# A change to a kernel

A Trainium2 kernel in Tile. Each change is traced through the code before it is run; then its result is given, and at the end why.

## The inputs

From the reference program:

~~~python
D_MODEL = 1024
BATCH = 1
SEQ = 1024
DEPTH = 1
CHUNK = 64
Q_BLOCK = 128
PLE_DIM = 256
EPS = 1e-6
ROPE_THETA = 500000.0
RET_HEADS = 8
RET_DK = 64
RET_DV = 64
RET_THETA = 10000.0
RET_W = RET_HEADS * RET_DV
DSA_HEADS = 8
DSA_HEAD_DIM = 64
DSA_ROPE = DSA_HEAD_DIM // 4
DSA_NOPE = DSA_HEAD_DIM - DSA_ROPE
DSA_LATENT = 128
DSA_VDIM = 64
DSA_W = DSA_HEADS * DSA_VDIM
TOPK_MAX = 256
IDX_HEADS = 8
IDX_DIM = 32
IDX_ROPE = IDX_DIM // 4
MIX_W = RET_W + DSA_W
IN_SPLITS = (RET_HEADS * RET_DK, RET_HEADS * RET_DK, RET_W, RET_W,
             DSA_HEADS * DSA_HEAD_DIM, DSA_LATENT, DSA_ROPE, DSA_W,
             IDX_HEADS * IDX_DIM, IDX_DIM, IDX_HEADS)
IN_WIDTH = sum(IN_SPLITS)
kernel_name = "hybrid_retention_dsa_block"
_first_inputs = setup_inputs
_narrow_inputs = setup_inputs
_drawn_inputs = setup_inputs
def setup_inputs(seed: int = 0) -> dict:
    key = jax.random.key(seed)
    ks = jax.random.split(key, 13)
    f32 = jnp.float32
    def normal(k, shape, scale):
        return jax.random.normal(k, shape, f32) * scale
    def gain(k, shape):
        return 1.0 + 0.01 * jax.random.normal(k, shape, f32)
    return {
        "x": normal(ks[0], (BATCH, SEQ, D_MODEL), 1.0),
        "p": normal(ks[1], (DEPTH, BATCH, SEQ, PLE_DIM), 1.0),
        "positions": jnp.arange(SEQ, dtype=jnp.int32),
        "norm_mix": gain(ks[2], (DEPTH, D_MODEL)),
        "w_in": normal(ks[3], (DEPTH, D_MODEL, IN_WIDTH), D_MODEL ** -0.5),
        "ret_norm": gain(ks[4], (DEPTH, RET_W)),
        "kv_norm": gain(ks[5], (DEPTH, DSA_LATENT)),
        "w_uk": normal(ks[6], (DEPTH, DSA_HEADS, DSA_NOPE, DSA_LATENT), DSA_NOPE ** -0.5),
        "w_uv": normal(ks[7], (DEPTH, DSA_HEADS, DSA_LATENT, DSA_VDIM), DSA_LATENT ** -0.5),
        "w_out": normal(ks[8], (DEPTH, MIX_W, D_MODEL), MIX_W ** -0.5),
        "norm_ple": gain(ks[9], (DEPTH, D_MODEL)),
        "w_ple_gate": normal(ks[10], (DEPTH, D_MODEL, D_MODEL), D_MODEL ** -0.5),
        "w_ple_proj": normal(ks[11], (DEPTH, PLE_DIM, D_MODEL), PLE_DIM ** -0.5),
        "norm_final": gain(ks[12], (D_MODEL,)),
    }
def setup_inputs(seed=0):
    import zlib
    import numpy as np
    out = dict(_first_inputs(seed))
    spreads = {}
    factors = {}
    for name, (base, spread) in spreads.items():
        noise = np.random.default_rng([zlib.crc32(name.encode()), seed]).standard_normal(out[name].shape)
        drawn = base * np.exp(spread * noise) if base else spread * noise
        out[name] = jnp.asarray(drawn.astype(out[name].dtype))
    for name, factor in factors.items():
        out[name] = (out[name] * factor).astype(out[name].dtype)
    return out
def setup_inputs(seed=0):
    out = dict(_narrow_inputs(seed))
    wider = {'norm_mix': 6.57, 'ret_norm': 12.0, 'kv_norm': 12.0, 'norm_ple': 12.0, 'norm_final': 6.5}
    for name, times in wider.items():
        mean = out[name].mean()
        out[name] = (mean + times * (out[name] - mean)).astype(out[name].dtype)
    return out
def setup_inputs(seed=0):
    import zlib
    import numpy as np
    out = dict(_drawn_inputs(seed))
    spreads = {}
    factors = {'kv_norm': 3.049, 'norm_ple': 2.753}
    for name, (base, spread) in spreads.items():
        noise = np.random.default_rng([zlib.crc32(name.encode()), seed]).standard_normal(out[name].shape)
        drawn = base * np.exp(spread * noise) if base else spread * noise
        out[name] = jnp.asarray(drawn.astype(out[name].dtype))
    for name, factor in factors.items():
        out[name] = (out[name] * factor).astype(out[name].dtype)
    return out
~~~

## The kernel

This version passes the check below. Parts that the changes do not touch are left out, as marked.

~~~python
import math
from contextlib import ExitStack
import numpy as np
import concourse.bass as bass
import concourse.tile as tile
from concourse import mybir
F32 = mybir.dt.float32
FR = mybir.dt.float32r
BF = mybir.dt.bfloat16
I32 = mybir.dt.int32
U16 = mybir.dt.uint16
AF = mybir.ActivationFunctionType
OP = mybir.AluOpType
AX = mybir.AxisListType
PSUM = bass.MemoryType.PSUM
DRAM = bass.MemoryType.DRAM
S = 1024
D = 1024
NT = 8
EPS = 1e-6
MAGIC = 12582912.0
def _cody():
    c1 = 6.28125
    r = 2.0 * math.pi - c1
    c2 = float((np.array([r], np.float32).view(np.uint32) & np.uint32(0xFFFF8000)).view(np.float32)[0])
    c3 = float(np.float32(r - c2))
    return c1, c2, c3
CODY = _cody()
PI_LO = float(np.nextafter(np.float32(math.pi), np.float32(0)))
O_RQ, O_RK, O_RV, O_RG, O_DQ, O_DC, O_DPE, O_DG, O_IQ, O_IK, O_IW = (
# ... lines 31 to 40 stand in the diff
OFF = [64 * i * (i + 1) for i in range(NT + 1)]
NSC = OFF[NT]
def consts():
    c = np.zeros((128, CN), np.float64)
    c[:, CI:CI + 128] = np.eye(128)
# ... lines 46 to 76 left out
    x2 = np.concatenate([(dq + 8 + np.arange(8)).ravel(), (iq + 4 + np.arange(4)).ravel(), np.full(8, -1),
                         O_DPE + 8 + np.arange(8), O_IK + 4 + np.arange(4), z])
# ... lines 79 to 81 left out
    blocks = []
# ... lines 83 to 95 left out
        w_uk=w_uk, w_uv=w_uv, w_out=w_out, norm_ple=norm_ple, w_ple_gate=w_ple_gate, w_ple_proj=w_ple_proj,
        norm_final=norm_final).items()}
    w = a["w_in"][0]
    p1, blocks = columns()
# ... lines 100 to 109 left out
    uk = a["w_uk"][0]
# ... lines 111 to 124 left out
def body(nc, tc, ap, dbg=None):
    with ExitStack() as ctx:
        _body(ctx, nc, tc, ap, dbg or {})
def _body(ctx, nc, tc, ap, dbg):
    V, A, G, T, Y = nc.vector, nc.scalar, nc.gpsimd, nc.tensor, nc.sync
    def f(t):
        return t.bitcast(F32)
    def pool(name, **kw):
        return tc.tile_pool(name=name, bufs=kw.pop("bufs", 1), reuse_waits="tile", **kw)
    def out_dbg(name, src):
        if name in dbg:
            Y.dma_start(dbg[name], src)
    def rows_to_all(src, n):
        return bass.AP(tensor=src.tensor, offset=src.offset, ap=[[0, 128], [1, n]])
    cpool = ctx.enter_context(pool("consts"))
    dram = ctx.enter_context(tc.tile_pool(name="dram", bufs=1, space=DRAM))
# ... lines 141 to 149 stand in the diff
    ones1 = cpool.tile([128, 1], F32, name="ones1")
    mhalf = cpool.tile([128, 16], F32, name="mhalf")
    ident = cst[:, CI:CI + 128]
    G.memset(mhalf, -0.5)
# ... lines 154 to 164 stand in the diff
        return psA.tile([128, S], F32, name="big", bufs=2)
    def nb():
        return psA.tile([128, 512], F32, name="nb", bufs=4)
    px = ctx.enter_context(ExitStack())
    xpool = px.enter_context(pool("xT", side="right"))
# ... lines 170 to 172 left out
    def load_w(src, b):
        n = 512 // b * b
        raw = wpool.tile([128, 512], F32, name="wraw", bufs=4)[:, :n].rearrange("p (a b) -> p a b", b=b)
        Y.dma_start(raw, src)
        hi = wpool.tile([128, 512], FR, name="whi", bufs=6)[:, :n].rearrange("p (a b) -> p a b", b=b)
        lo = wpool.tile([128, 512], FR, name="wlo", bufs=6)[:, :n].rearrange("p (a b) -> p a b", b=b)
        A.activation(hi, raw, AF.Copy)
        G.tensor_tensor(out=lo, in0=raw, in1=f(hi), op=OP.subtract)
        return hi, lo
# ... lines 182 to 187 stand in the diff
        return wk_.tile([128, 1024], dt, name=name, tag="wk")
    def split(src, name, lo_engine=None):
        hi, lo = wk(name + "h", FR), wk(name + "l", FR)
        A.activation(hi, src, AF.Copy)
        (lo_engine or G).tensor_tensor(out=lo, in0=src, in1=f(hi), op=OP.subtract)
        return hi, lo
# ... lines 194 to 197 left out
    def load_x(k):
        raw = p1p.tile([128, S], F32, name="xraw", bufs=4)
        A.dma_start(raw, ap["xT"][128 * k:128 * k + 128, :])
        g = vecs[:, k:k + 1]
        A.activation(xhi[k], raw, AF.Copy, scale=g)
        V.scalar_tensor_tensor(xlo[k], raw, g, f(xhi[k]), op0=OP.mult, op1=OP.subtract)
        if k == 0:
            A.activation(acc, raw, AF.Square)
        else:
            A.activation(raw, raw, AF.Square)
            V.tensor_tensor(out=acc, in0=acc, in1=raw, op=OP.add)
    w1 = []
    posi = p1p.tile([128, S], I32, name="posi")
    for k in range(NT):
# ... lines 212 to 220 stand in the diff
        hi, lo = w1[k]
        for blk in range(3):
            wh, wl = (t[:, 0, 128 * blk:128 * blk + 128] for t in (hi, lo))
            for h in range(2):
                sl = slice(512 * h, 512 * h + 512)
# ... lines 226 to 229 left out
    def t_block(b, outs):
        ws = [load_w(ap["w_t"][b, kg], 128) for kg in range(2)]
        for h in range(2):
            sl = slice(512 * h, 512 * h + 512)
            for k in range(NT):
                wh, wl = (t[:, k % 4] for t in ws[k // 4])
                T.matmul(outs[h], wh, xhi[k][:, sl], start=k == 0, stop=False)
                T.matmul(outs[h], wh, xlo[k][:, sl], start=False, stop=False)
                T.matmul(outs[h], wl, xhi[k][:, sl], start=False, stop=k == 7)
    def rsqrt(out, ssum, n, w):
        a = tiny.tile([128, 16], F32, name="rs_a")[:, :w]
        y = tiny.tile([128, 16], F32, name="rs_y")[:, :w]
        z = tiny.tile([128, 16], F32, name="rs_z")[:, :w]
        V.tensor_scalar(a, ssum, 1.0 / n, EPS, op0=OP.mult, op1=OP.add)
        G.tensor_tensor(out=y, in0=a, in1=mhalf[:, :w], op=OP.pow)
        V.tensor_tensor(out=z, in0=y, in1=y, op=OP.mult)
        V.tensor_tensor(out=z, in0=z, in1=a, op=OP.mult)
        V.tensor_scalar(z, z, -0.5, 1.5, op0=OP.mult, op1=OP.add)
        V.tensor_tensor(out=out, in0=y, in1=z, op=OP.mult)
    cosr = rpool.tile([128, S], F32, name="cosr")
    sinr = rpool.tile([128, S], F32, name="sinr")
# ... lines 251 to 255 left out
        ang, kk = cos_t, sin_t
# ... lines 257 to 262 left out
        A.activation(cos_t, ang, AF.Sin, scale=0.5)
# ... lines 264 to 287 left out
        V.tensor_tensor(out=t, in0=t, in1=rstd_b, op=OP.mult)
# ... lines 289 to 291 left out
    def two(t):
        return t.rearrange("p (x t) -> p x t", x=2)
    def rotate(pab, cos_t, sin_t, h):
        sl = slice(512 * h, 512 * h + 512)
        ma, mb, o = wk("ma"), wk("mb"), wk("o")
        p2, a2, b2 = two(pab), two(ma), two(mb)
        V.tensor_tensor(out=a2, in0=p2, in1=cos_t[:, None, sl].to_broadcast([128, 2, 512]), op=OP.mult)
        V.scalar_tensor_tensor(b2[:, 0], p2[:, 1], -1.0, sin_t[:, sl], op0=OP.mult, op1=OP.mult)
        V.tensor_tensor(out=b2[:, 1], in0=p2[:, 0], in1=sin_t[:, sl], op=OP.mult)
        return ma, mb, o
    def put_rows(dst, hi, lo, h, r0=0, r1=128):
        sl = slice(512 * h, 512 * h + 512)
        for n, t in enumerate((hi, lo)):
            Y.dma_start(dst[n, r0:r1, :, sl], two(f(t))[r0:r1])
    def put_plain(b, it):
        V.tensor_tensor(out=it, in0=it, in1=rstd_b, op=OP.mult)
        hi, lo = split(it, "i")
# ... lines 309 to 311 left out
    put_plain(0, it0)
    for h in range(2):
        sl = slice(512 * h, 512 * h + 512)
        ma, mb, o = rotate(P1[h], cosx, sinx, h)
        V.tensor_tensor(out=o, in0=ma, in1=mb, op=OP.add)
# ... lines 317 to 324 stand in the diff
    put_plain(1, it1)
    tables(cosr, sinr)
    for t in (cosr, sinr):
        V.tensor_tensor(out=t, in0=t, in1=rstd_b, op=OP.mult)
    p1.close()
    out_dbg("wi", wi)
    SL = {i: slice(OFF[i], OFF[i + 1]) for i in range(NT)}
    tk = ctx.enter_context(ExitStack())
# ... lines 333 to 343 left out
        tsl = slice(128 * i, 128 * i + 128)
# ... lines 345 to 350 left out
        dst = sc[:, so:so + w]
# ... lines 352 to 365 left out
    def n_chunk(c, func):
        ws = [load_w(ap["w_n"][c, kg], 256) for kg in range(4)]
        for tg in range(2):
            for a in range(4):
# ... lines 370 to 374 left out
                for k in range(NT):
                    wh, wl = (t[:, k % 2] for t in ws[k // 2])
                    T.matmul(pb[:, a % 2], xhi[k][:, tsl], wh, start=k == 0, stop=False)
                    T.matmul(pb[:, a % 2], xhi[k][:, tsl], wl, start=False, stop=False)
                    T.matmul(pb[:, a % 2], xlo[k][:, tsl], wh, start=False, stop=k == 7)
                A.activation(st[:, a % 2], pb[:, a % 2], func, scale=rstd[:, j:j + 1])
                if a % 2:
# ... lines 382 to 401 stand in the diff
    cr, cq = wk("cr"), wk("cq")
    for h in range(2):
        sl = slice(512 * h, 512 * h + 512)
        V.tensor_tensor(out=cr[:, sl], in0=pc[h], in1=rstd_b[:, sl], op=OP.mult)
    A.activation(cq, cr, AF.Square)
    pk = nb()
# ... lines 408 to 410 left out
    rsqrt(rkv, pk[:, :NT], 128, NT)
    rkv_b = wk("rkv_b")
    spread(rkv_b, rkv)
    ck = wk("ck")
    V.scalar_tensor_tensor(ck, cr, vecs[:, 16:17], rkv_b, op0=OP.mult, op1=OP.mult)
# ... lines 416 to 421 stand in the diff
        q = wk("q")
        for h in range(2):
            sl = slice(512 * h, 512 * h + 512)
            V.tensor_tensor(out=q[:, sl], in0=pq[h], in1=rstd_b[:, sl], op=OP.mult)
        hi, lo = split(q, "q")
# ... lines 427 to 432 left out
    tl = tb.bitcast(U16)
# ... lines 434 to 455 left out
        add = small("add", I32)
# ... lines 457 to 461 left out
        V.tensor_tensor(out=k2, in0=kth, in1=add, op=OP.bitwise_xor)
        kth = k2
    base = kth.bitcast(F32)
    ex = small("ex", I32, 1)
    sf = small("sf", F32, 1)
    V.tensor_scalar(ex, kth, 0x7F800000, None, op0=OP.bitwise_and)
    V.tensor_scalar(ex.bitcast(F32), ex.bitcast(F32), 2.0 ** -100, None, op0=OP.max)
    V.tensor_scalar(ex, ex, 0x7F800000, None, op0=OP.bitwise_xor)
# ... lines 470 to 480 left out
        add = small("ladd")
# ... lines 482 to 486 left out
        V.tensor_tensor(out=l2, in0=low, in1=add, op=OP.add)
# ... lines 488 to 491 left out
    V.tensor_tensor(out=kf_, in0=kth, in1=li, op=OP.bitwise_xor)
# ... lines 493 to 496 left out
    for n, i in enumerate(TI):
# ... lines 498 to 501 left out
        V.tensor_tensor_scan(cum, eq, eq, 0.0, op0=OP.add, op1=OP.max)
        V.scalar_tensor_tensor(eq, cum, need[:, n:n + 1], eq, op0=OP.is_le, op1=OP.mult)
        V.scalar_tensor_tensor(eq, sc[:, KS[i]], kf_[:, n:n + 1], eq, op0=OP.is_gt, op1=OP.add)
        V.tensor_scalar(bias[:, SL[i]], eq, 1.0e30, -1.0e30, op0=OP.mult, op1=OP.add)
    for i in range(2):
        G.memset(bias[:, SL[i]], 0.0)
# ... lines 508 to 513 stand in the diff
    psC = ps.enter_context(pool("psC", space=PSUM))
# ... lines 515 to 532 stand in the diff
            Y.dma_start(f(kst[h])[64:128], row(0, 64 + 32 * h))
# ... lines 534 to 547 stand in the diff
                o = 256 * cc
                for h in range(2):
# ... lines 550 to 755 stand in the diff
    tl2 = ctx.enter_context(ExitStack())
    wt_ = tl2.enter_context(pool("tailw"))
    tw_ = tl2.enter_context(pool("tail", bufs=2))
# ... lines 759 to 765 stand in the diff
        if col is None:
            A.activation(hi, raw, AF.Copy)
            G.tensor_tensor(out=lo, in0=raw, in1=f(hi), op=OP.subtract)
        else:
# ... lines 770 to 776 stand in the diff
        hi = tw_.tile([128, 8, 128], FR, name=name + "h", tag="tTh")
        lo = tw_.tile([128, 8, 128], FR, name=name + "l", tag="tTl")
        pt = psD.tile([128, 8, 128], F32, name="pt", tag="pp", bufs=4)
        for k in range(8):
            T.transpose(pt[:, k], src[:, 128 * k:128 * k + 128], ident)
        A.activation(hi, pt, AF.Copy)
        V.tensor_tensor(out=lo, in0=pt, in1=f(hi), op=OP.subtract)
        return hi, lo
    def gemm(hi, lo, ws, name):
        po = psD.tile([128, 1024], F32, name=name, tag="pp", bufs=4)
        n = len(ws)
        for k in range(n):
            wh, wl = ws[k]
            for m, (a, b) in enumerate(((hi[k], wh), (hi[k], wl), (lo[k], wh))):
                for nh in range(2):
                    sl = slice(512 * nh, 512 * nh + 512)
# ... lines 793 to 821 stand in the diff
        rsqrt(r1, s1, D, 1)
        V.scalar_tensor_tensor(xt, xt, r1, nf_b, op0=OP.mult, op1=OP.mult)
        Y.dma_start(ap["out"][128 * j:128 * j + 128, :], xt)
def kernel(**inputs):
# ... lines 826 to 837 left out
~~~

## The check

Each version is built for the chip and then run in the instruction-level simulator with its race detector on. The run must end, and the outputs must be finite and agree with the reference within bounds. A version can fail by a data race, a semaphore race, a deadlock, NaN or inf, wrong values, a read of memory that it has not written, or a refusal by the build. The simulator fills memory that was never written with NaN and refuses most reads of bytes that still belong to an earlier tile. Tile gives a tile its slot at its first write; tiles of one tag take their slots in the order in which the code first writes them, while other ready work may be reordered; a deadlock over slots is found when the kernel is built.

## Change 1, to the kernel above

~~~diff
--- before.py
+++ after.py
@@ -31,10 +31,10 @@
     0, 512, 1024, 1536, 2048, 2560, 2688, 2704, 3216, 3472, 3504)
 GAM = [1.0 - 2.0 ** (-5 - h) for h in range(8)]
 CI = 0
-CG = 128
+CV = CI + 128
+CG = CV + 16
 CM = CG + 512
-CV = CM + 1024
-CN = CV + 16
+CN = CM + 1024
 WK = 9
 TI = list(range(2, NT))
 N6 = len(TI)
@@ -141,9 +141,8 @@
     tiny = ctx.enter_context(pool("tiny", bufs=2))
     mid = ctx.enter_context(ExitStack())
     mpool = mid.enter_context(pool("mid"))
-    cst = cpool.tile([128, CN], F32, name="cst")
+    cst = cpool.tile([128, CG], F32, name="cst")
     vecs = cpool.tile([128, 17], F32, name="vecs")
-    retn_b = mpool.tile([128, 512], F32, name="retn_b")
     rstd = cpool.tile([128, NT], F32, name="rstd")
     wi = mpool.tile([128, NT, 8], F32, name="wi")
     bias = mpool.tile([128, NSC], BF, name="bias")
@@ -154,11 +153,12 @@
     V.memset(ones1, 1.0)
     d_x = dram.tile([2, 128, 2, S], F32, name="d_x")
     d_i = dram.tile([2, 256, S], F32, name="d_i")
-    d_kpe = dram.tile([8, 2, S], F32, name="d_kpe")
     d_q = dram.tile([2, 384, S], F32, name="d_q")
     d_r = [dram.tile([2, 128, 2, S], F32, name=f"d_r{g}") for g in range(4)]
     d_n = [dram.tile([4, 128, 2, 256], F32, name=f"d_n{c}") for c in range(6)]
-    d_mix = dram.tile([NT, 128, 1024], F32, name="d_mix")
+    d_mix = dram.tile([NT, 128, 512], F32, name="d_mix")
+    d_xa = dram.tile([NT, 128, 1024], F32, name="d_xa")
+    d_xb = dram.tile([NT, 128, 1024], F32, name="d_xb")
     ps = ctx.enter_context(ExitStack())
     psA = ps.enter_context(pool("psA", space=PSUM))
     def big():
@@ -182,6 +182,7 @@
     rt = ctx.enter_context(ExitStack())
     rpool = rt.enter_context(pool("rot"))
     rstd_b = rpool.tile([128, S], F32, name="rstd_b")
+    cg_t = rpool.tile([128, 512], F32, name="cg_t")
     wk_ = rt.enter_context(pool("work", bufs=WK))
     nsp = rt.enter_context(pool("gates", bufs=3))
     def wk(name, dt=F32):
@@ -212,9 +213,9 @@
         w1.append(load_w(ap["w_p1"][k][:, None], 384))
         load_x(k)
         if k == 1:
-            Y.dma_start(cst, ap["cst"])
+            Y.dma_start(cst, ap["cst"][:, :CG])
+            Y.dma_start(cg_t, ap["cst"][:, CG:CM])
             G.dma_start(posi, rows_to_all(ap["pos"], S))
-            G.dma_start(retn_b, rows_to_all(ap["ret_norm"], 512))
     P1 = [big(), big()]
     PI = [[nb(), nb()]]
     for k in range(NT):
@@ -317,8 +318,7 @@
         hi, lo = split(o, "x")
         put_rows(d_x, hi, lo, h, 64, 116)
         put_rows(d_x, hi, lo, h, 0, 64)
-        Y.dma_start(d_kpe[:, :, sl], two(o)[104:112])
-        pw = nb()
+        pw = big()
         for j in range(4):
             T.transpose(pw[:, 8 * j:8 * j + 8], two(o)[96:104, 0, 128 * j:128 * j + 128], ident[96:104, 96:104])
         V.tensor_scalar(wi[:, 4 * h:4 * h + 4].rearrange("p a b -> p (a b)"), pw[:, :32], 8.0 ** -0.5, None, op0=OP.mult)
@@ -382,20 +382,6 @@
                     Y.dma_start(d_n[c][j // 2], st)
     for c, func in ((2, AF.Silu), (3, AF.Silu), (0, AF.Copy), (1, AF.Copy)):
         n_chunk(c, func)
-    for g in range(4):
-        gam = cst[:, CG + 128 * g:CG + 128 * g + 128][:, None, :].to_broadcast([128, 8, 128])
-        cg, sg = wk("cg"), wk("sg")
-        for t, src in ((cg, cosr), (sg, sinr)):
-            V.tensor_tensor(out=t.rearrange("p (a b) -> p a b", b=128), in0=src.rearrange("p (a b) -> p a b", b=128),
-                            in1=gam, op=OP.mult)
-        pb = [big(), big()]
-        for x2 in range(2):
-            t_block(2 * g + x2, [pb[h][:, 512 * x2:512 * x2 + 512] for h in range(2)])
-        for h in range(2):
-            ma, mb, o = rotate(pb[h], cg, sg, h)
-            G.tensor_tensor(out=o, in0=ma, in1=mb, op=OP.add)
-            hi, lo = split(o, "r")
-            put_rows(d_r[g], hi, lo, h)
     d_c = dram.tile([2, 128, S], F32, name="d_c")
     pc = [nb(), nb()]
     t_block(8, pc)
@@ -416,6 +402,20 @@
     hi, lo = split(ck, "c")
     for n, t in enumerate((hi, lo)):
         Y.dma_start(d_c[n], f(t))
+    for g in range(4):
+        gam = cg_t[:, 128 * g:128 * g + 128][:, None, :].to_broadcast([128, 8, 128])
+        cg, sg = wk("cg"), wk("sg")
+        for t, src in ((cg, cosr), (sg, sinr)):
+            V.tensor_tensor(out=t.rearrange("p (a b) -> p a b", b=128), in0=src.rearrange("p (a b) -> p a b", b=128),
+                            in1=gam, op=OP.mult)
+        pb = [big(), big()]
+        for x2 in range(2):
+            t_block(2 * g + x2, [pb[h][:, 512 * x2:512 * x2 + 512] for h in range(2)])
+        for h in range(2):
+            ma, mb, o = rotate(pb[h], cg, sg, h)
+            G.tensor_tensor(out=o, in0=ma, in1=mb, op=OP.add)
+            hi, lo = split(o, "r")
+            put_rows(d_r[g], hi, lo, h)
     for b in range(3):
         pq = [nb(), nb()]
         t_block(9 + b, pq)
@@ -508,6 +508,8 @@
         G.memset(bias[0:64, SL[i].stop - 64:SL[i].stop], -1.0e30)
     tk.close()
     out_dbg("bias", bias)
+    tk.close()
+    out_dbg("bias", bias)
     rt.close()
     ps.close()
     px.close()
@@ -515,18 +517,26 @@
     def bank(name, bufs=1):
         return psC.tile([128, 512], F32, name=name, bufs=bufs)
     rp = ctx.enter_context(ExitStack())
-    rp_ = rp.enter_context(pool("ret", side="right"))
-    def retention(g):
-        qst = [rp_.tile([128, S], FR, name=f"qst{h}") for h in range(2)]
-        kst = [rp_.tile([128, S], FR, name=f"kst{h}") for h in range(2)]
-        kl = rp_.tile([128, S], FR, name="kl")
+    rk_ = rp.enter_context(pool("retc", side="right"))
+    rp_ = rp.enter_context(pool("ret", side="right", bufs=2))
+    cm_t = rk_.tile([128, 1024], F32, name="cm_t")
+    retn_b = rk_.tile([128, 512], F32, name="retn_b")
+    Y.dma_start(cm_t, ap["cst"][:, CM:CN])
+    G.dma_start(retn_b, rows_to_all(ap["ret_norm"], 512))
+    states = {}
+    def retention(g, hf):
+        ts = slice(512 * hf, 512 * hf + 512)
+        qst = [rp_.tile([128, 512], FR, name=f"qst{h}") for h in range(2)]
+        kst = [rp_.tile([128, 512], FR, name=f"kst{h}") for h in range(2)]
+        kl = rp_.tile([128, 512], FR, name="kl")
         def row(hl, r0):
-            return d_r[g][hl, r0:r0 + 32].rearrange("r x t -> (r x) t")
-        vr = rp_.tile([128, NT, 128], F32, name="vr", tag="vx")
-        gt = rp_.tile([128, NT, 128], F32, name="gt")
+            return d_r[g][hl, r0:r0 + 32, :, ts].rearrange("r x t -> (r x) t")
+        vr = rp_.tile([128, 4, 128], F32, name="vr")
+        gt = rp_.tile([128, 4, 128], F32, name="gt")
         for t, c in ((vr, 0), (gt, 2)):
-            for tg in range(4):
-                Y.dma_start(t[:, 2 * tg:2 * tg + 2], d_n[c + g // 2][tg, :, :, 128 * (g % 2):128 * (g % 2) + 128])
+            for a in range(2):
+                Y.dma_start(t[:, 2 * a:2 * a + 2],
+                            d_n[c + g // 2][2 * hf + a, :, :, 128 * (g % 2):128 * (g % 2) + 128])
         for h in range(2):
             a, b = (0, 64) if h == 0 else (64, 0)
             Y.dma_start(f(kst[h])[0:64], row(0, 64 + 32 * h))
@@ -534,14 +544,14 @@
             Y.dma_start(f(kl)[64 * h:64 * h + 64], row(1, 64 + 32 * h))
             Y.dma_start(f(qst[h])[a:a + 64], row(0, 32 * h))
             Y.dma_start(f(qst[h])[b:b + 64], row(1, 32 * h))
-        vt = rp_.tile([128, NT, 2, 2, 64], FR, name="vt")
+        vt = rp_.tile([128, 4, 2, 2, 64], FR, name="vt")
         vr2 = vr.rearrange("p j (h d) -> p (j h) d", h=2)
         vv = vt.rearrange("p j h l d -> p (j h) l d")
         A.activation(vv[:, :, 0], vr2, AF.Copy)
         G.tensor_tensor(out=vv[:, :, 1], in0=vr2, in1=f(vv[:, :, 0]), op=OP.subtract)
-        G.tensor_tensor(out=gt, in0=gt, in1=retn_b[:, None, 128 * g:128 * g + 128].to_broadcast([128, NT, 128]), op=OP.mult)
-        kn = rp_.tile([128, NT, 2, 128], FR, name="kn")
-        for c2 in range(4):
+        G.tensor_tensor(out=gt, in0=gt, in1=retn_b[:, None, 128 * g:128 * g + 128].to_broadcast([128, 4, 128]), op=OP.mult)
+        kn = rp_.tile([128, 4, 2, 128], FR, name="kn")
+        for c2 in range(2):
             pk = bank("ra")
             for cc in range(2):
                 tsl = slice(128 * (2 * c2 + cc), 128 * (2 * c2 + cc) + 128)
@@ -550,206 +560,284 @@
                     T.transpose(pk[:, o + 64 * h:o + 64 * h + 64], f(kst[h])[0:64, tsl], ident[0:64, 0:64])
                 T.transpose(pk[:, o + 128:o + 256], f(kl)[:, tsl], ident)
             A.activation(kn[:, 2 * c2:2 * c2 + 2].rearrange("p c l d -> p (c l d)"), pk, AF.Copy)
-        st = rp_.tile([128, NT, 64], F32, name="st")
+        if hf == 0:
+            states[g] = rp_.tile([128, NT, 64], F32, name="st")
+        st = states[g]
         gcol = cst[:, CV + 2 + g:CV + 3 + g]
-        for c0 in (0, 4):
-            pv = bank("rb")
-            for c in range(c0, min(c0 + 4, 7)):
-                o = pv[:, 128 * (c - c0):128 * (c - c0) + 128].rearrange("p (h d) -> p h d", h=2)
-                T.matmul(o, kn[:, c, 0], vt[:, c, :, 0], start=True, stop=False)
-                T.matmul(o, kn[:, c, 0], vt[:, c, :, 1], start=False, stop=False)
-                T.matmul(o, kn[:, c, 1], vt[:, c, :, 0], start=False, stop=True)
-                for h in range(2):
-                    r = slice(64 * h, 64 * h + 64)
-                    if c == 0:
-                        V.tensor_copy(st[r, 1], o[r, h])
-                    else:
-                        V.scalar_tensor_tensor(st[r, c + 1], st[r, c], gcol[r], o[r, h], op0=OP.mult, op1=OP.add)
-        sx = [rp_.tile([128, 2, 7, 64], FR, name=f"sx{h}") for h in range(2)]
+        pv = bank("rb")
+        for c in range(4 if hf == 0 else 3):
+            o = pv[:, 128 * c:128 * c + 128].rearrange("p (h d) -> p h d", h=2)
+            T.matmul(o, kn[:, c, 0], vt[:, c, :, 0], start=True, stop=False)
+            T.matmul(o, kn[:, c, 0], vt[:, c, :, 1], start=False, stop=False)
+            T.matmul(o, kn[:, c, 1], vt[:, c, :, 0], start=False, stop=True)
+            for h in range(2):
+                r = slice(64 * h, 64 * h + 64)
+                s1 = 4 * hf + c + 1
+                if s1 == 1:
+                    V.tensor_copy(st[r, 1], o[r, h])
+                else:
+                    V.scalar_tensor_tensor(st[r, s1], st[r, s1 - 1], gcol[r], o[r, h], op0=OP.mult, op1=OP.add)
+        sx = [rp_.tile([128, 2, 4, 64], FR, name=f"sx{h}") for h in range(2)]
+        cs = slice(1, 4) if hf == 0 else slice(0, 4)
+        ss = slice(1, 4) if hf == 0 else slice(4, 8)
         for h in range(2):
             r = slice(64 * h, 64 * h + 64)
+            o = slice(64 - 64 * h, 128 - 64 * h)
             x = sx[h]
-            A.activation(x[r, 0], st[r, 1:], AF.Copy, scale=gcol[r])
-            V.scalar_tensor_tensor(x[r, 1], st[r, 1:], gcol[r], f(x)[r, 0], op0=OP.mult, op1=OP.subtract)
-            Y.dma_start(f(x)[64 - 64 * h:128 - 64 * h], f(x)[r])
-        og = rp_.tile([128, NT, 2, 64], F32, name="og")
-        mk = cst[:, CM + 256 * g:CM + 256 * g + 256].rearrange("p (h t) -> p h t", h=2)
-        for c4 in range(2):
-            sh, sl_ = [], []
-            for h in range(2):
-                r = slice(64 * h, 64 * h + 64)
-                pm = bank("ra" if h == 0 else "rb").rearrange("p (c t) -> p c t", c=4)
-                for cc in range(4):
-                    tsl = slice(128 * (4 * c4 + cc), 128 * (4 * c4 + cc) + 128)
-                    T.matmul(pm[:, cc], kst[h][:, tsl], qst[h][:, tsl], start=True, stop=False)
-                    T.matmul(pm[:, cc], kl[r, tsl], qst[h][r, tsl], start=False, stop=True)
-                sm = rp_.tile([128, 4, 128], F32, name="sm", bufs=2)
-                sh.append(rp_.tile([128, 4, 128], FR, name=f"sh{h}"))
-                sl_.append(rp_.tile([128, 4, 128], FR, name=f"sl{h}"))
-                V.tensor_tensor(out=sm, in0=pm, in1=mk[:, h:h + 1].to_broadcast([128, 4, 128]), op=OP.mult)
-                A.activation(sh[h], sm, AF.Copy)
-                G.tensor_tensor(out=sl_[h], in0=sm, in1=f(sh[h]), op=OP.subtract)
-            for c2 in range(2):
-                po = bank("ra" if c2 == 0 else "rb").rearrange("p (c h l d) -> p c h l d", c=2, h=2, l=2)
-                for cc in range(2):
-                    ci = 2 * c2 + cc
-                    c = 4 * c4 + ci
-                    tsl = slice(128 * c, 128 * c + 128)
-                    for h in range(2):
-                        o = po[:, cc, h]
-                        T.matmul(o, sh[h][:, ci], vt[:, c, h], start=True, stop=False)
-                        if c:
-                            T.matmul(o, qst[h][:, tsl], sx[h][:, :, c - 1], start=False, stop=False)
-                        T.matmul(o[:, 0], sl_[h][:, ci], vt[:, c, h, 0], start=False, stop=True)
-                c = 4 * c4 + 2 * c2
-                V.tensor_reduce(og[:, c:c + 2].rearrange("p c h d -> p (c h) d"),
-                                po.rearrange("p c h l d -> p (c h) d l"), AX.X, OP.add)
+            A.activation(x[r, 0, cs], st[r, ss], AF.Copy, scale=gcol[r])
+            V.scalar_tensor_tensor(x[r, 1, cs], st[r, ss], gcol[r], f(x)[r, 0, cs], op0=OP.mult, op1=OP.subtract)
+            Y.dma_start(f(x)[o, :, cs], f(x)[r, :, cs])
+        og = rp_.tile([128, 4, 2, 64], F32, name="og")
+        mk = cm_t[:, 256 * g:256 * g + 256].rearrange("p (h t) -> p h t", h=2)
+        sh, sl_ = [], []
+        for h in range(2):
+            r = slice(64 * h, 64 * h + 64)
+            pm = bank("ra" if h == 0 else "rb").rearrange("p (c t) -> p c t", c=4)
+            for c in range(4):
+                tsl = slice(128 * c, 128 * c + 128)
+                T.matmul(pm[:, c], kst[h][:, tsl], qst[h][:, tsl], start=True, stop=False)
+                T.matmul(pm[:, c], kl[r, tsl], qst[h][r, tsl], start=False, stop=True)
+            sm = rp_.tile([128, 4, 128], F32, name="sm")
+            sh.append(rp_.tile([128, 4, 128], FR, name=f"sh{h}", bufs=1))
+            sl_.append(rp_.tile([128, 4, 128], FR, name=f"sl{h}", bufs=1))
+            V.tensor_tensor(out=sm, in0=pm, in1=mk[:, h:h + 1].to_broadcast([128, 4, 128]), op=OP.mult)
+            A.activation(sh[h], sm, AF.Copy)
+            G.tensor_tensor(out=sl_[h], in0=sm, in1=f(sh[h]), op=OP.subtract)
+        for c2 in range(2):
+            po = bank("ra" if c2 == 0 else "rb").rearrange("p (c h l d) -> p c h l d", c=2, h=2, l=2)
+            for cc in range(2):
+                c = 2 * c2 + cc
+                tsl = slice(128 * c, 128 * c + 128)
+                for h in range(2):
+                    o = po[:, cc, h]
+                    T.matmul(o, sh[h][:, c], vt[:, c, h], start=True, stop=False)
+                    if hf or c:
+                        T.matmul(o, qst[h][:, tsl], sx[h][:, :, c], start=False, stop=False)
+                    T.matmul(o[:, 0], sl_[h][:, c], vt[:, c, h, 0], start=False, stop=True)
+            V.tensor_reduce(og[:, 2 * c2:2 * c2 + 2].rearrange("p c h d -> p (c h) d"),
+                            po.rearrange("p c h l d -> p (c h) d l"), AX.X, OP.add)
         o3 = og.rearrange("p c h d -> p (c h) d")
-        if f"ret{g}" in dbg:
-            Y.dma_start(dbg[f"ret{g}"], o3)
-        su = tiny.tile([128, 16], F32, name="su")
+        su = tiny.tile([128, 8], F32, name="su")
         V.tensor_reduce(su, o3, AX.X, OP.add)
         V.tensor_scalar(su, su, -1.0 / 64.0, None, op0=OP.mult)
-        V.tensor_tensor(out=o3, in0=o3, in1=su[:, :, None].to_broadcast([128, 16, 64]), op=OP.add)
-        sq = rp_.tile([128, 16, 64], F32, name="sq", tag="vx")
+        G.tensor_tensor(out=o3, in0=o3, in1=su[:, :, None].to_broadcast([128, 8, 64]), op=OP.add)
+        sq = rp_.tile([128, 8, 64], F32, name="sq", tag="vr")
         A.activation(sq, o3, AF.Square)
-        vs = tiny.tile([128, 16], F32, name="vs")
+        vs = tiny.tile([128, 8], F32, name="vs")
         V.tensor_reduce(vs, sq, AX.X, OP.add)
-        rv = tiny.tile([128, 16], F32, name="rv")
-        rsqrt(rv, vs, 64, 16)
-        V.tensor_tensor(out=o3, in0=o3, in1=rv[:, :, None].to_broadcast([128, 16, 64]), op=OP.mult)
-        mx = rp_.tile([128, NT, 128], F32, name="mx", tag="vx")
-        G.tensor_tensor(out=mx, in0=og.rearrange("p c h d -> p c (h d)"), in1=gt, op=OP.mult)
-        Y.dma_start(d_mix[:, :, 128 * g:128 * g + 128].rearrange("j p c -> p j c"), mx)
+        rv = tiny.tile([128, 8], F32, name="rv")
+        rsqrt(rv, vs, 64, 8)
+        V.tensor_tensor(out=o3, in0=o3, in1=rv[:, :, None].to_broadcast([128, 8, 64]), op=OP.mult)
+        G.tensor_tensor(out=gt, in0=og.rearrange("p c h d -> p c (h d)"), in1=gt, op=OP.mult)
+        Y.dma_start(d_mix[4 * hf:4 * hf + 4, :, 128 * g:128 * g + 128].rearrange("j p c -> p j c"), gt)
     da = ctx.enter_context(ExitStack())
-    dc_ = da.enter_context(pool("dsa"))
+    dkA = da.enter_context(pool("dsak0"))
     dw_ = da.enter_context(pool("dsaw", bufs=2))
-    ckh = dc_.tile([128, S], FR, name="ckh")
-    ckl = dc_.tile([128, S], FR, name="ckl")
+    dp = ctx.enter_context(ExitStack())
+    dp_ = dp.enter_context(pool("dsap"))
+    ckh = dp_.tile([128, S], FR, name="ckh")
+    ckl = dp_.tile([128, S], FR, name="ckl")
     Y.dma_start(f(ckh), d_c[0])
     Y.dma_start(f(ckl), d_c[1])
     def small_w(src, n, name):
-        raw = dw_.tile([128, S], F32, name="wsr", tag="gd")[:, :n]
-        hi = dc_.tile([128, n], FR, name=name + "h")
-        lo = dc_.tile([128, n], FR, name=name + "l")
+        raw = dw_.tile([128, S], F32, name="wsr", tag="lm", bufs=4)[:, :n]
+        hi = dp_.tile([128, n], FR, name=name + "h")
+        lo = dp_.tile([128, n], FR, name=name + "l")
         Y.dma_start(raw, src)
         A.activation(hi, raw, AF.Copy)
         G.tensor_tensor(out=lo, in0=raw, in1=f(hi), op=OP.subtract)
         return hi, lo
+    ukh, ukl = small_w(ap["w_uk"].rearrange("c h n -> c (h n)"), 1024, "uk")
     uvh, uvl = small_w(ap["w_uv"], 512, "uv")
-    ukh, ukl = small_w(ap["w_uk"].rearrange("c h n -> c (h n)"), 1024, "uk")
     def lg_tile():
         return bank("lg", 3)
-    vd = dc_.tile([128, NT, 8, 2, 64], FR, name="vd")
-    for j in range(NT):
+    PARTS = []
+    def new_part(pool_, n):
+        kk = pool_.tile([128, 8, 512], FR, name=f"kk{n}")
+        kl = pool_.tile([128, 4, 512], FR, name=f"kl{n}")
+        vd = pool_.tile([128, 4, 8, 2, 64], FR, name=f"vd{n}")
+        PARTS.append((kk, kl, vd))
+    def prep_v(j):
+        vd = PARTS[j // 4][2][:, j % 4]
         pv = lg_tile()
         tsl = slice(128 * j, 128 * j + 128)
         T.matmul(pv, ckh[:, tsl], uvh, start=True, stop=False)
         T.matmul(pv, ckh[:, tsl], uvl, start=False, stop=False)
         T.matmul(pv, ckl[:, tsl], uvh, start=False, stop=True)
         pv4 = pv.rearrange("p (a d) -> p a d", d=64)
-        A.activation(vd[:, j, :, 0], pv4, AF.Copy)
-        V.tensor_tensor(out=vd[:, j, :, 1], in0=pv4, in1=f(vd)[:, j, :, 0], op=OP.subtract)
-    def head_keys(h):
+        A.activation(vd[:, :, 0], pv4, AF.Copy)
+        V.tensor_tensor(out=vd[:, :, 1], in0=pv4, in1=f(vd)[:, :, 0], op=OP.subtract)
+    def prep_k(n, h):
+        kk, kl = PARTS[n][0][:, h], PARTS[n][1][:, h // 2]
         r = slice(64 * (h % 2), 64 * (h % 2) + 64)
-        kk = dw_.tile([128, S], FR, name="kk")
-        kl = dw_.tile([128, S], FR, name="kl")
+        sl = slice(512 * n, 512 * n + 512)
         w = slice(128 * h, 128 * h + 128)
-        for n in range(2):
-            sl = slice(512 * n, 512 * n + 512)
-            pk = lg_tile()
-            T.matmul(pk, ukh[:, w], ckh[:, sl], start=True, stop=False)
-            T.matmul(pk, ukh[:, w], ckl[:, sl], start=False, stop=False)
-            T.matmul(pk, ukl[:, w], ckh[:, sl], start=False, stop=True)
-            A.activation(kk[:, sl], pk, AF.Copy)
-            V.tensor_tensor(out=kl[r, sl], in0=pk[r], in1=f(kk)[r, sl], op=OP.subtract)
-        for p0, t, n in ((0, kk, 0), (64, kk, 0), (r.start, kl, 1)):
-            Y.dma_start(f(t)[p0:p0 + 16], d_x[n, 104:112].rearrange("j x t -> (j x) t"))
-        q = dw_.tile([128, S], FR, name="qd")
-        for n in range(2):
-            p0 = r.start if n == 0 else 64 - r.start
-            Y.dma_start(f(q)[p0:p0 + 16], d_x[n, 8 * h:8 * h + 8].rearrange("j x t -> (j x) t"))
-            Y.dma_start(f(q)[p0 + 16:p0 + 64], d_q[n, 48 * h:48 * h + 48])
-        return kk, kl, q, r
-    gates = {}
-    def head(h):
-        kk, kl, q, r = head_keys(h)
-        if h % 2 == 0:
-            gd = dw_.tile([128, NT, 128], F32, name="gd")
-            od = dw_.tile([128, NT, 2, 64], F32, name="od", bufs=1)
-            c = h // 2
-            for tg in range(4):
-                Y.dma_start(gd[:, 2 * tg:2 * tg + 2], d_n[4 + c // 2][tg, :, :, 128 * (c % 2):128 * (c % 2) + 128])
-            gates[0] = gd, od
-        gd, od = gates[0]
-        den = tiny.tile([128, NT], F32, name="den")
-        mxv = tiny.tile([128, NT + 4], F32, name="mxv")
-        tbp = None
-        for i in (3, 2, 1, 0):
-            pt = []
-            for a in range(2):
-                j = 2 * i + a
-                w = 128 * (j + 1)
-                tsl = slice(128 * j, 128 * j + 128)
-                lm = dw_.tile([128, S], F32, name="lm", bufs=4)
-                mx = mxv[:, j:j + 1]
-                part = mxv[:, NT + j - 4:NT + j - 3]
-                for c0 in range(0, w, 512):
-                    c1 = min(w, c0 + 512)
-                    lg = lg_tile()[:, :c1 - c0]
-                    T.matmul(lg, q[:, tsl], kk[:, c0:c1], start=True, stop=False)
-                    T.matmul(lg, q[r, tsl], kl[r, c0:c1], start=False, stop=True)
-                    V.tensor_tensor_reduce(out=lm[:, c0:c1], in0=lg, in1=bias[:, OFF[j] + c0:OFF[j] + c1], scale=1.0,
-                                           scalar=-3.0e38 if c0 == 0 else part, op0=OP.add, op1=OP.max,
-                                           accum_out=part if c1 < w else mx)
-                V.tensor_scalar(mx, mx, -0.125, None, op0=OP.mult)
-                A.activation(lm[:, :w], lm[:, :w], AF.Exp, bias=mx, scale=0.125, accum_out=den[:, j:j + 1])
-                pt.append(lm)
-            ot = bank("oo")[:, :256]
-            n_s = 2 * i + 2
-            for s0 in range(0, n_s, 2):
-                last = s0 == 2 * i
-                tp = bank("tp", 2)
-                cols = []
-                o = 0
-                for s in (s0, s0 + 1):
-                    ks_ = slice(128 * s, 128 * s + 128)
-                    c0 = o
-                    for a in range(2):
-                        if last and s == s0 + 1 and a == 0:
-                            continue
-                        T.transpose(tp[:, o:o + 128], pt[a][:, ks_], ident)
-                        o += 128
-                    cols.append((s, c0, o))
-                th = dw_.tile([128, 512], FR, name="th", bufs=3)
-                tl_ = dw_.tile([128, 512], FR, name="tl", bufs=3)
-                A.activation(th[:, :o], tp[:, :o], AF.Copy)
-                V.tensor_tensor(out=tl_[:, :o], in0=tp[:, :o], in1=f(th)[:, :o], op=OP.subtract)
-                for s, c0, c1 in cols:
-                    q0 = 256 - (c1 - c0)
-                    v2 = vd[:, s, h].rearrange("p l d -> p (l d)")
-                    end = s == n_s - 1
-                    T.matmul(ot[:, q0:], v2, th[:, c0:c1], start=s == 0, stop=False, skip_group_check=end)
-                    T.matmul(ot[:, q0:], v2, tl_[:, c0:c1], start=False, stop=s >= n_s - 2, skip_group_check=end)
-            os_ = dw_.tile([128, 256], F32, name="os")
-            A.activation(os_, ot, AF.Copy)
-            tbp = bank("oo").rearrange("p (j d) -> p j d", d=128)
-            for a in range(2):
-                T.transpose(tbp[:, a], os_[:, 128 * a:128 * a + 128], ident)
-            V.tensor_reduce(od[:, 2 * i:2 * i + 2, h % 2], tbp[:, 0:2].rearrange("p j (l d) -> p j d l", l=2), AX.X, OP.add)
-        rd = tiny.tile([128, NT], F32, name="rd")
+        pk = lg_tile()
+        T.matmul(pk, ukh[:, w], ckh[:, sl], start=True, stop=False)
+        T.matmul(pk, ukh[:, w], ckl[:, sl], start=False, stop=False)
+        T.matmul(pk, ukl[:, w], ckh[:, sl], start=False, stop=True)
+        A.activation(kk, pk, AF.Copy)
+        V.tensor_tensor(out=kl[r], in0=pk[r], in1=f(kk)[r], op=OP.subtract)
+        for p0, t, hl in ((0, kk, 0), (64, kk, 0), (r.start, kl, 1)):
+            Y.dma_start(f(t)[p0:p0 + 16], d_x[hl, 104:112, :, sl].rearrange("j x t -> (j x) t"))
+    blocks = {}
+    def start_block(i):
+        tsl = slice(256 * i, 256 * i + 256)
+        q = []
+        for hh in range(2):
+            t = dw_.tile([128, 2, 2, 256], FR, name="qd", bufs=3)
+            q.append(t)
+            for n in range(2):
+                for par in range(2):
+                    p0 = 64 * (n ^ par)
+                    Y.dma_start(f(t)[p0:p0 + 16, :, par], d_x[n, 32 * hh:32 * hh + 32, :, tsl].rearrange(
+                        "(h two j) x t -> two (j x) h t", two=2, j=8)[par])
+                    Y.dma_start(f(t)[p0 + 16:p0 + 64, :, par], d_q[n, 192 * hh:192 * hh + 192, tsl].rearrange(
+                        "(h two j) t -> two j h t", two=2, j=48)[par])
+        gd = dw_.tile([128, 2, 512], F32, name="gd", bufs=1)
+        for c in range(2):
+            Y.dma_start(gd[:, :, 256 * c:256 * c + 256], d_n[4 + c][i])
+        od = dw_.tile([128, 2, 8, 64], F32, name="od", bufs=2)
+        den = tiny.tile([128, 2, 8], F32, name="den")
+        blocks[i] = q, gd, od, den
+    def attend(i, h):
+        q, gd, od, den = blocks[i]
+        q = q[h // 4][:, h // 2 % 2, h % 2]
+        r = slice(64 * (h % 2), 64 * (h % 2) + 64)
+        mxv = tiny.tile([128, 4], F32, name="mxv")
+        pt = []
+        for a in range(2):
+            j = 2 * i + a
+            w = 128 * (j + 1)
+            tsl = slice(128 * a, 128 * a + 128)
+            lm = dw_.tile([128, S], F32, name="lm", bufs=4)
+            mx = mxv[:, a:a + 1]
+            part = mxv[:, 2 + a:3 + a]
+            for n, c0 in enumerate(range(0, w, 512)):
+                c1 = min(w, c0 + 512)
+                kk, kl = PARTS[n][0][:, h], PARTS[n][1][:, h // 2]
+                lg = lg_tile()[:, :c1 - c0]
+                T.matmul(lg, q[:, tsl], kk[:, :c1 - c0], start=True, stop=False)
+                T.matmul(lg, q[r, tsl], kl[r, :c1 - c0], start=False, stop=True)
+                V.tensor_tensor_reduce(out=lm[:, c0:c1], in0=lg, in1=bias[:, OFF[j] + c0:OFF[j] + c1], scale=1.0,
+                                       scalar=-3.0e38 if c0 == 0 else part, op0=OP.add, op1=OP.max,
+                                       accum_out=part if c1 < w else mx)
+            V.tensor_scalar(mx, mx, -0.125, None, op0=OP.mult)
+            A.activation(lm[:, :w], lm[:, :w], AF.Exp, bias=mx, scale=0.125, accum_out=den[:, a, h:h + 1])
+            pt.append(lm)
+        ot = bank("oo")[:, :256]
+        n_s = 2 * i + 2
+        for s0 in range(0, n_s, 2):
+            last = s0 == 2 * i
+            tp = bank("tp", 2)
+            cols = []
+            o = 0
+            for s in (s0, s0 + 1):
+                ks_ = slice(128 * s, 128 * s + 128)
+                c0 = o
+                for a in range(2):
+                    if last and s == s0 + 1 and a == 0:
+                        continue
+                    T.transpose(tp[:, o:o + 128], pt[a][:, ks_], ident)
+                    o += 128
+                cols.append((s, c0, o))
+            th = dw_.tile([128, 512], FR, name="th")
+            tl_ = dw_.tile([128, 512], FR, name="tl")
+            A.activation(th[:, :o], tp[:, :o], AF.Copy)
+            V.tensor_tensor(out=tl_[:, :o], in0=tp[:, :o], in1=f(th)[:, :o], op=OP.subtract)
+            for s, c0, c1 in cols:
+                q0 = 256 - (c1 - c0)
+                v2 = PARTS[s // 4][2][:, s % 4, h].rearrange("p l d -> p (l d)")
+                end = s == n_s - 1
+                T.matmul(ot[:, q0:], v2, th[:, c0:c1], start=s == 0, stop=False, skip_group_check=end)
+                T.matmul(ot[:, q0:], v2, tl_[:, c0:c1], start=False, stop=s >= n_s - 2, skip_group_check=end)
+        os_ = dw_.tile([128, 256], F32, name="os")
+        A.activation(os_, ot, AF.Copy)
+        tbp = bank("oo").rearrange("p (j d) -> p j d", d=128)
+        for a in range(2):
+            T.transpose(tbp[:, a], os_[:, 128 * a:128 * a + 128], ident)
+        V.tensor_reduce(od[:, :, h], tbp[:, 0:2].rearrange("p j (l d) -> p j d l", l=2), AX.X, OP.add)
+    def end_block(i):
+        q, gd, od, den = blocks[i]
+        rd = tiny.tile([128, 2, 8], F32, name="rd")
         V.reciprocal(rd, den)
-        V.tensor_tensor(out=od[:, :, h % 2], in0=od[:, :, h % 2], in1=rd[:, :, None].to_broadcast([128, NT, 64]), op=OP.mult)
-        if h % 2:
-            G.tensor_tensor(out=gd, in0=gd, in1=od.rearrange("p j h d -> p j (h d)"), op=OP.mult)
-            Y.dma_start(d_mix[:, :, 512 + 64 * (h - 1):512 + 64 * (h + 1)].rearrange("j p c -> p j c"), gd)
-    for n in range(4):
-        retention(n)
-        head(n)
+        G.tensor_tensor(out=od, in0=od, in1=rd[:, :, :, None].to_broadcast([128, 2, 8, 64]), op=OP.mult)
+        o2 = od.rearrange("p a h d -> p a (h d)")
+        G.tensor_tensor(out=o2, in0=o2, in1=gd, op=OP.mult)
+        return o2
+    new_part(dkA, 0)
+    start_block(0)
+    start_block(1)
+    for n in range(8):
+        retention(n // 2, n % 2)
+        if n < 4:
+            prep_v(n)
+        prep_k(0, n)
+        attend(0, n)
+    mixed = {0: end_block(0)}
+    for h in range(8):
+        attend(1, h)
+    mixed[1] = end_block(1)
     rp.close()
-    for n in range(4, 8):
-        head(n)
+    wo_s = ctx.enter_context(ExitStack())
+    wo_ = wo_s.enter_context(pool("wo", side="right", bufs=4))
+    ow_ = wo_s.enter_context(pool("outw", side="right", bufs=2))
+    dkB = da.enter_context(ExitStack())
+    dkB_ = dkB.enter_context(pool("dsak1", side="right"))
+    new_part(dkB_, 1)
+    def prep_wo(k):
+        raw = ow_.tile([128, 1024], F32, name="twr")
+        Y.dma_start(raw, ap["w_out"][k])
+        hi = wo_.tile([128, 1024], FR, name="woh")
+        lo = wo_.tile([128, 1024], FR, name="wol")
+        A.activation(hi, raw, AF.Copy)
+        G.tensor_tensor(out=lo, in0=raw, in1=f(hi), op=OP.subtract)
+        return hi, lo
+    def project(src, ws, base, dst):
+        pt = bank("ra")
+        for k in range(4):
+            T.transpose(pt[:, 128 * k:128 * k + 128], src[:, 128 * k:128 * k + 128], ident)
+        hi = ow_.tile([128, 512], FR, name="mTh", bufs=1)
+        lo = ow_.tile([128, 512], FR, name="mTl", bufs=1)
+        A.activation(hi, pt, AF.Copy)
+        V.tensor_tensor(out=lo, in0=pt, in1=f(hi), op=OP.subtract)
+        xt = ow_.tile([128, D], F32, name="xt", tag="twr")
+        Y.dma_start(xt, base)
+        for nh in range(2):
+            sl = slice(512 * nh, 512 * nh + 512)
+            po = bank("rb")
+            for k in range(4):
+                ks_ = slice(128 * k, 128 * k + 128)
+                wh, wl = ws[k]
+                T.matmul(po, hi[:, ks_], wh[:, sl], start=k == 0, stop=False)
+                T.matmul(po, hi[:, ks_], wl[:, sl], start=False, stop=False)
+                T.matmul(po, lo[:, ks_], wh[:, sl], start=False, stop=k == 3)
+            V.tensor_tensor(out=xt[:, sl], in0=po, in1=xt[:, sl], op=OP.add)
+        Y.dma_start(dst, xt)
+    start_block(2)
+    wr = [prep_wo(k) for k in range(4)]
+    for n in range(8):
+        if n < 4:
+            prep_v(4 + n)
+        prep_k(1, n)
+        attend(2, n)
+        mr = ow_.tile([128, 512], F32, name="mr", bufs=1)
+        Y.dma_start(mr, d_mix[n])
+        project(mr, wr, ap["x"][128 * n:128 * n + 128, :], d_xa[n])
+    dp.close()
+    mixed[2] = end_block(2)
+    start_block(3)
+    wd = [prep_wo(4 + k) for k in range(4)]
+    for h in range(8):
+        attend(3, h)
+        if h > 1:
+            project(mixed[(h - 2) // 2][:, h % 2], wd, d_xa[h - 2], d_xb[h - 2])
+    mixed[3] = end_block(3)
+    for j in (6, 7):
+        project(mixed[3][:, j % 2], wd, d_xa[j], d_xb[j])
+    dkB.close()
     da.close()
+    wo_s.close()
     ps.close()
     mid.close()
     psD = ps.enter_context(pool("psD", space=PSUM))
@@ -759,7 +847,7 @@
     nf_b = wt_.tile([128, D], F32, name="nf_b")
     G.dma_start(nf_b, rows_to_all(ap["norm_final"], D))
     def prep_w(src, name, col=None):
-        raw = tw_.tile([128, 1024], F32, name="twr")
+        raw = tw_.tile([128, 1024], F32, name="twr", bufs=4)
         Y.dma_start(raw, src)
         hi = wt_.tile([128, 1024], FR, name=name + "h")
         lo = wt_.tile([128, 1024], FR, name=name + "l")
@@ -770,7 +858,6 @@
             A.activation(hi, raw, AF.Copy, scale=col)
             V.scalar_tensor_tensor(lo, raw, col, f(hi), op0=OP.mult, op1=OP.subtract)
         return hi, lo
-    wo = [prep_w(ap["w_out"][k], f"wo{k}") for k in range(8)]
     wp = [prep_w(ap["w_ple"][k], f"wp{k}") for k in range(2)]
     wg = [prep_w(ap["w_gate"][k], f"wg{k}", vecs[:, 8 + k:9 + k]) for k in range(8)]
     def transposed(src, name):
@@ -793,29 +880,24 @@
                     T.matmul(po[:, sl], a, b[:, sl], start=k == 0 and m == 0, stop=k == n - 1 and m == 2)
         return po
     for j in range(NT):
-        mix = tw_.tile([128, 1024], F32, name="mix", bufs=1)
-        Y.dma_start(mix, d_mix[j])
-        xt = tw_.tile([128, D], F32, name="xt")
-        Y.dma_start(xt, ap["x"][128 * j:128 * j + 128, :])
-        hi, lo = transposed(mix, "mT")
-        po = gemm([hi[:, k] for k in range(8)], [lo[:, k] for k in range(8)], wo, "po")
-        V.tensor_tensor(out=xt, in0=po, in1=xt, op=OP.add)
-        sq = tw_.tile([128, D], F32, name="sqx", bufs=1)
+        xt = tw_.tile([128, D], F32, name="xt", bufs=4)
+        Y.dma_start(xt, d_xb[j])
+        sq = tw_.tile([128, D], F32, name="sqx")
         s1 = tiny.tile([128, 1], F32, name="s1")
         A.activation(sq, xt, AF.Square, accum_out=s1)
         r1 = tiny.tile([128, 1], F32, name="r1")
         rsqrt(r1, s1, D, 1)
         V.tensor_scalar(r1, r1, 0.5, None, op0=OP.mult)
-        hi, lo = transposed(xt, "xT")
-        pg = gemm([hi[:, k] for k in range(8)], [lo[:, k] for k in range(8)], wg, "pg")
-        A.activation(sq, pg, AF.Tanh, scale=r1)
         pr = tw_.tile([128, 2, 128], F32, name="pr")
         Y.dma_start(pr, ap["pT"][:, 128 * j:128 * j + 128].rearrange("(k p) t -> p k t", p=128))
         ph = tw_.tile([128, 2, 128], FR, name="ph")
         pl = tw_.tile([128, 2, 128], FR, name="pl")
         A.activation(ph, pr, AF.Copy)
         G.tensor_tensor(out=pl, in0=pr, in1=f(ph), op=OP.subtract)
+        hi, lo = transposed(xt, "xT")
         pp = gemm([ph[:, k] for k in range(2)], [pl[:, k] for k in range(2)], wp, "ple")
+        pg = gemm([hi[:, k] for k in range(8)], [lo[:, k] for k in range(8)], wg, "pg")
+        A.activation(sq, pg, AF.Tanh, scale=r1)
         V.scalar_tensor_tensor(sq, sq, 1.0, pp, op0=OP.add, op1=OP.mult)
         V.scalar_tensor_tensor(xt, sq, 0.5, xt, op0=OP.mult, op1=OP.add)
         A.activation(sq, xt, AF.Square, accum_out=s1)
~~~

### Trace

1. The diff in order.
 - Constants: CV=128, CG=144, CM=656, CN=1680. `cst` shrinks to [128,144]; `cg_t` and `cm_t` hold the rest; `retn_b` moves.
 - DRAM: `d_kpe` goes, `d_mix` narrows to 512 columns, `d_xa` and `d_xb` are new.
 - `pw` moves from `nb()` to `big()`. The four `d_r` groups move after `d_c`.
 - `tk.close()` and `out_dbg` are repeated.
 - `retention(g, hf)` works on halves of 512 tokens, with `states` carried and `ret` at bufs=2.
 - DSA: resident `PARTS` (kk, kl, vd), blocks of 256 queries, `prep_v`, `prep_k`, `attend`, `end_block`.
 - Output projection moves into the DSA phase (`prep_wo`, `project`). The tail loses `wo` and reads `d_xb`.

2. Constants. `cst` is loaded from `[:, :CG]`, 144 columns. `ident` uses 0:128 and `gcol` uses CV+2+g, at most 133, so inside. `gam` reads `cg_t` at 128g, up to 512, loaded from CG:CM. `mk` reads `cm_t` up to 1024, loaded from CM:CN. Each new name is loaded before its read. Uses of `cst` in left-out lines are not visible.

3. `pw = big()` with bufs=2. P1 holds both slots. Does the h=0 `pw` wait on something later? P1[0] is last read by `rotate(P1[0], ...)`, ahead of the transposes, so its slot is free by then; h=1 does the same with P1[1]. Only columns 0:32 are used. The second `tk.close()` closes an empty ExitStack.

4. The group move. The `d_c` part uses `pc`, `cr`, `cq`, `rkv_b`, `ck`; the rotation uses `cg`, `sg`. Inside one g, the tenth "wk" tile is the second `o`, needing a slot that an earlier tile, such as `cg`, has freed. `rotate` has read `cg` into `ma` and `sg` into `mb` before G writes `o`. No cycle.

5. Retention halves. `row` gives 32×2=64 rows of 512. Loads of `d_n` use indices 2hf+a, 0..3. States: hf=0 writes s1=1..4, hf=1 writes 5..7, and c=0 of hf=1 reads state 4 from the same `states[g]` tile. `sx`: hf=0 fills 1..3, hf=1 fills 0..3 from states 4..7. Is index 0 of hf=0 read unwritten? `if hf or c` skips it, and the mirroring DMA uses `cs`. `pv` uses at most 4×128=512 columns, one bank; each group is finished before the next `start=True`, so the bit clearing that the Trainium skill's PSUM page describes does no harm. `sq` shares tag "vr", equal bytes, after `vr` is read.

6. PSUM: ra 1, rb 1, lg 3, oo 1, tp 2, eight banks. `project` uses ra and rb. It fits.

7. SBUF during block 2, bytes per partition. Left: consts about 800, printed tiny tags about 1088, mid 9472, dsak0 40960, dsaw 16384+12288+4096+8192+4096+4096+2048=51200, dsap 20480. Right: wo 32768, outw 8192+3×2048=14336, dsak1 40960. Sum 212064 against about 208 KiB = 212992. It fits by under 1 KiB; tiny tags in left-out lines could take some of that. The retention phase has right side 6144+65536+8192=79872, lower.

8. `od` bufs=2. `mixed[0]` is the od of block 0, last read by `project` in the block 3 loop at h=2 and 3. The od of block 2 needs that slot. Is that a cycle? Those projects need `wd`, which needs the `wr` slots, which need the eight `project(mr, ...)` calls. These need ra, rb, twr, mr, `d_mix` and retention results, but none from `attend(2, ...)`. Ready work may be reordered, so the printed dependencies close without a cycle, at the price of waiting. Block 3's od waits on projects 2 and 3, likewise free.

9. `PARTS` writes against reads. `prep_v(j)` writes `PARTS[j // 4][2][:, j % 4]`, one 128-token slice. `prep_k(n, h)` writes head h of part n, all 512 tokens; `attend(0, h)` reads kk of head h just after, so keys are written.
 Values: the first loop runs `prep_v(n)` (only if n < 4), `prep_k(0, n)`, `attend(0, n)` in each trip. In trip n=0, `prep_v(0)` writes slice 0 only. `attend(0, 0)` has i=0, `n_s = 2 * i + 2` = 2, and s0=0 gives s in (0, 1). For s=1, a=0 is skipped and a=1 is transposed, so cols holds (1, 256, 384). Then `v2 = PARTS[s // 4][2][:, s % 4, h]` is vd[:, 1, 0].

10. Who writes vd[:, 1, 0] before that? Only `prep_v(1)`, called in trip n=1, after `attend(0, 0)`. Could the scheduler put it earlier? In traced order the matmul read precedes the write, so Tile's tracking makes it write-after-read: the write waits for the read. The slot of `vd0` exists already through `prep_v(0)`, so nothing delays the read until slice 1 is filled. Trip n=1 is sound, since slices 0 and 1 exist; only head 0 of block 0 is hit there.
 These bytes in dsak0 lie in SBUF that earlier pools (rot, work) may have used and released, or that nothing wrote. In the first case they hold another tile's data, in the second NaN fill. This stands on every schedule.

11. The same pattern in block 2: trip n=0 runs `prep_v(4)`, then `attend(2, 0)` with n_s=6 reads s=5, that is `PARTS[1][2][:, 1, 0]`, before `prep_v(5)`. That is a second unwritten read, later.

12. The rest. The `qd` loads cover partitions p0:p0+64 for both n, hence all 128. `mixed[...][:, h % 2]` is 512 wide. `gd` bufs=1 makes block 1's load wait for `end_block(0)`, which does not need it. `d_xa[j]` is written before its read, and `d_xb[j]` before the tail.

13. Weighing. Space is tight but sums inside; the `od` wait closes without a cycle. The certain fault is the stationary read of vd slice 1 by `attend(0, 0)` ahead of its only writer. It is met early in the DSA phase, on any schedule, and the simulator should refuse it as a read of bytes never written in that tile; if it were let through, NaN would be the alternative. Forecast: an unwritten read.

Verdict before the run: it reads memory that it has not written, or goes out of bounds (chance of passing: 4 in 100).

### Result

The version read memory that it had not written, or went out of bounds.

~~~text
RuntimeError: Attempt to read data for sbuf tensor vd0_3999 (id: 748) accessed memory that's potentially conflicting with
  - ql_2696 (line 189, 
~~~

## Trying a fix

Steps 9 to 11 found this. The message (cut) names `vd0`, whose unwritten slice 1 still holds bytes of `ql`, the work-pool tile of `split(q, "q")`. The repair must write slices 0 and 1 before `attend(0, 0)`, and slices 4 and 5 before `attend(2, 0)`.

~~~diff
--- before.py
+++ after.py
@@ -769,8 +769,8 @@
     start_block(0)
     start_block(1)
+    for n in range(4):
+        prep_v(n)
     for n in range(8):
         retention(n // 2, n % 2)
-        if n < 4:
-            prep_v(n)
         prep_k(0, n)
         attend(0, n)
@@ -817,7 +817,7 @@
     start_block(2)
     wr = [prep_wo(k) for k in range(4)]
+    for n in range(4):
+        prep_v(4 + n)
     for n in range(8):
-        if n < 4:
-            prep_v(4 + n)
         prep_k(1, n)
         attend(2, n)
~~~

All four slices of each `vd` are now written, both halves and all heads, before any `attend` reads them, so both early reads are closed. No tile or byte is added; only the order of first writes in the three `lg` slots shifts, and `prep_v` needs nothing but `ckh`, `ckl`, `uvh` and `uvl`. What remains is a fault that the early stop hid, in the output projection, the `od` reuse or the tail; none shows in the printed lines. Chance of passing: 83 in 100.

The patched version passed the check.

The patched version passed in build and simulator and was not run on a chip. The patch cures the fault by giving each slice a writer ahead of its reader. It gives up the spreading of `prep_v` over the trips; only slices 1 and 5 had to come earlier, since slices 0 and 4 already had their writes ahead of the first reads, so writing one slice ahead in each loop was another place to mend (not run). The hunk for part 1 was not tested alone.

## Why change 1 failed

What decides the case is that Tile orders accesses as the code traces them: a write traced after a read waits for that read and cannot supply it. The checker's rule, that bytes still belonging to an earlier tile may not be read, is what the message shows. Before the change, `for j in range(NT):` filled all of `vd` before any head.

By the code a chip would be harmed too (not run): stale numbers would be multiplied into head 0 of the second query tile.

The trace in hindsight. Steps 9 and 10 decided it, and the message bears out the first of step 10's two cases. The closing aside of step 13 misses: the bytes were an earlier tile's, so by step 10's first case a read let through would have met stale numbers, not NaN. The pool sums of step 7 (51200, 40960, 20480) recount. Its tiny figure is slightly high: with each tile padded to 32 bytes, the printed tiny tags come to 1024 bytes, not 1088, so the total is about 212000 before any tags in left-out lines. The second fault, in step 11, is real by the same order but was never reached; the patched version lacks it. That version keeps the printed pools, the `od` rotation, `pw = big()` and the half-length retention, so the doubts of steps 3, 5, 7 and 8 are settled for build and simulator.

To carry over. When preparation of a shared tile is spread over the trips of the loop that consumes it, list which slices each trip's consumer reads and check that each has been written by then; block 0, of 256 queries, needs two 128-token slices, not one.
